# A change to a kernel

A Trainium2 kernel in Tile for eight cores. Each change is traced through the code before it is run; then its result is given, and at the end why.

## The inputs

From the reference program:

~~~python
D_MODEL = 1024
BATCH = 1
SEQ = 1024
DEPTH = 2
DEC_BATCH = 1
DEC_SEQ = 512
PAST_LEN = 128
GRID_W = 64
NA_HEADS = 8
NA_HEAD_DIM = 64
NA_WIN_ROWS = 8
NA_WIN_COLS = 16
NA_W = NA_HEADS * NA_HEAD_DIM
CONV_CH = 512
CONV_WIDTH = 31
MLA_HEADS = 8
MLA_NOPE = 64
MLA_ROPE = 32
MLA_V = 64
Q_LORA = 256
KV_LORA = 128
ROPE_THETA = 10000.0
ATTN_BLOCK = 128
MLA_W = MLA_HEADS * MLA_V
FNET_GROUPS = 4
FNET_GROUP_DIM = 128
FNET_W = FNET_GROUPS * FNET_GROUP_DIM
PLE_DIM = 256
EPS = 1e-6
N_EVEN = (DEPTH + 1) // 2
N_ODD = DEPTH // 2
EVEN_SPLITS = (NA_W, NA_W, NA_W, NA_W, CONV_CH, CONV_CH, CONV_CH)
ODD_SPLITS = (Q_LORA, KV_LORA, MLA_ROPE, MLA_W, FNET_W, FNET_W)
EVEN_IN = sum(EVEN_SPLITS)
ODD_IN = sum(ODD_SPLITS)
kernel_name = "hybrid_natten_conformer_mla_fnet_encoder"
_drawn_inputs = setup_float32
def setup_float32(seed: int = 0) -> dict:
    key = jax.random.key(0)
    ks = jax.random.split(key, 24)
    f32 = jnp.float32
    def nrm(k, shape, fan_in):
        return jax.random.normal(k, shape, f32) * (fan_in ** -0.5)
    def gain(k, shape):
        return 1.0 + 0.02 * jax.random.normal(k, shape, f32)
    return {
        "x_prompt": jax.random.normal(ks[0], (BATCH, SEQ, D_MODEL), f32),
        "x_sample": jax.random.normal(ks[1], (DEC_BATCH, DEC_SEQ, D_MODEL), f32),
        "p_prompt": jax.random.normal(ks[2], (DEPTH, BATCH, SEQ, PLE_DIM), f32),
        "p_sample": jax.random.normal(ks[3], (DEPTH, DEC_BATCH, DEC_SEQ, PLE_DIM), f32),
        "g_pre": gain(ks[4], (DEPTH, D_MODEL)),
        "g_post": gain(ks[5], (DEPTH, D_MODEL)),
        "w_ple": nrm(ks[6], (DEPTH, PLE_DIM, D_MODEL), PLE_DIM),
        "w_ple_gate": nrm(ks[7], (DEPTH, D_MODEL, D_MODEL), D_MODEL),
        "w_in_e": nrm(ks[8], (N_EVEN, D_MODEL, EVEN_IN), D_MODEL),
        "rpb": 0.1 * jax.random.normal(ks[9], (N_EVEN, NA_HEADS, 2 * NA_WIN_ROWS - 1, 2 * NA_WIN_COLS - 1), f32),
        "dw_w": nrm(ks[10], (N_EVEN, CONV_WIDTH, CONV_CH), CONV_WIDTH),
        "dw_b": 0.02 * jax.random.normal(ks[11], (N_EVEN, CONV_CH), f32),
        "cln_g": gain(ks[12], (N_EVEN, CONV_CH)),
        "cln_b": 0.02 * jax.random.normal(ks[13], (N_EVEN, CONV_CH), f32),
        "w_out_e": nrm(ks[14], (N_EVEN, NA_W + CONV_CH, D_MODEL), NA_W + CONV_CH),
        "w_in_o": nrm(ks[15], (N_ODD, D_MODEL, ODD_IN), D_MODEL),
        "q_norm_g": gain(ks[16], (N_ODD, Q_LORA)),
        "kv_norm_g": gain(ks[17], (N_ODD, KV_LORA)),
        "w_uq": nrm(ks[18], (N_ODD, Q_LORA, MLA_HEADS * (MLA_NOPE + MLA_ROPE)), Q_LORA),
        "w_ukv": nrm(ks[19], (N_ODD, KV_LORA, MLA_HEADS * (MLA_NOPE + MLA_V)), KV_LORA),
        "w_out_o": nrm(ks[20], (N_ODD, MLA_W + FNET_W, D_MODEL), MLA_W + FNET_W),
    }
def setup_float32(seed=0):
    import zlib
    import numpy as np
    out = dict(_drawn_inputs(seed))
    spreads = {}
    factors = {'g_post': 2.951,
     'rpb': 3.265,
     'cln_g': 3.467,
     'cln_b': 3.714,
     'q_norm_g': 8.0,
     'kv_norm_g': 8.0}
    for name, (base, spread) in spreads.items():
        noise = np.random.default_rng([zlib.crc32(name.encode()), seed]).standard_normal(out[name].shape)
        drawn = base * np.exp(spread * noise) if base else spread * noise
        out[name] = __import__('jax').numpy.asarray(drawn.astype(out[name].dtype))
    for name, factor in factors.items():
        out[name] = (out[name] * factor).astype(out[name].dtype)
    return out
def setup_inputs():
    return {k: jnp.asarray(v).astype(jnp.bfloat16) for k, v in setup_float32(0).items()}
~~~

## The kernel

This version passes the check below. Parts that the changes do not touch are left out, as marked.

~~~python
import numpy as np
from concourse import mybir, bass
F16 = mybir.dt.float16
BF = mybir.dt.bfloat16
F32 = mybir.dt.float32
AF = mybir.ActivationFunctionType
ALU = mybir.AluOpType
AX = mybir.AxisListType
EPS = 1e-6
GROUP = [list(range(8))]
A2A = "R p S f -> S p R f"
AG = "R p f -> S p R f"
C8 = ("core_a", "core_b", "hbm")
def input_shard_spec():
    return {
        "p_prompt": (None, None, C8, None),
        "p_sample": (None, None, C8, None),
        "rpb": (None, C8, None, None),
        "dw_w": (None, None, C8),
        "dw_b": (None, C8),
    }
def _masks():
# ... lines 23 to 27 left out
    for half in range(2):
# ... lines 29 to 31 left out
        for lo, n, kind in ((7, 9, "A"), (3, 12, "B"), (2, 9, "C"), (3, 9, "D")):
# ... lines 33 to 38 left out
            ok = np.broadcast_to(col & row, (4, 32, 18, 40)).reshape(128, 18, 40)[:, lo:lo + n]
            out.append(np.where(ok, 0.0, -60000.0).reshape(128, n * 40))
    return np.concatenate(out, 1).astype(np.float16)
def _consts():
    eye = np.eye(128, dtype=np.float16)
# ... lines 44 to 51 left out
    for k in range(65):
        ma[k, k] = 1
        if 0 < k < 64:
            ma[k, 128 - k] = 1
            mb[k, k] = -1
            mb[k, 128 - k] = 1
    return np.concatenate([eye, flip, e2, dft, ma, mb], 1).astype(np.float16)
def _seq_tables():
    out = []
    for S, n in ((1024, 128), (512, 64)):
        cols = np.arange(257) if S == 512 else np.concatenate([np.arange(257), 256 + np.arange(257)])
        t = 2 * np.pi * (np.outer(np.arange(S), cols) % S) / S
        tab = np.stack([np.cos(t), np.sin(t)]) / np.sqrt(S)
        out.append(tab.reshape(2, 8, n, len(cols)).transpose(0, 2, 1, 3).reshape(2 * n, 8 * len(cols)).astype(np.float16))
    sign = np.ones((256, 1), np.float32)
    sign[128:] = -1
    return out[0], out[1], sign
def _rope_tables():
    inv = 10000.0 ** (-np.arange(0, 32, 2) / 32)
    out = []
    for j in range(8):
        pos = np.concatenate([j * 128 + np.arange(128), j * 64 + np.arange(64)])
        ang = np.concatenate([inv, inv])[:, None] * pos[None, :]
        sgn = np.where(np.arange(32) < 16, -1.0, 1.0)[:, None]
        co, si = np.tile(np.cos(ang), (4, 1)), np.tile(np.sin(ang) * sgn, (4, 1))
        out.append(np.concatenate([co * 96 ** -0.5, si * 96 ** -0.5, co, si], 1))
    return np.concatenate(out, 0).astype(np.float16)
DBG = None
def kernel(tc, ins, outs):
    nc = tc.nc
    PE, ACT, DVE, POOL, SP = nc.tensor, nc.scalar, nc.vector, nc.gpsimd, nc.sync
    pid = nc.partition_id()
    def dbg(name, ap):
        if DBG is None or name not in DBG:
            return
        d = nc.dram_tensor("dbg_" + name, list(ap.shape), ap.dtype)
        SP.dma_start(out=d[:], in_=ap)
# ... lines 89 to 95 left out
    rpb_d = nc.dram_tensor("rpb_pad", [21 * 80], F16)
    with tc.sbuf_pool(name="main", bufs=1) as mp, \
            tc.sbuf_pool(name="work", bufs=2) as wk, \
            tc.psum_pool(name="psum", bufs=1) as pp:
        NB = {"m": 2, "s": 2, "t": 2, "o": 1, "f": 1}
        alt = [0]
        def ps(shape, dt=F32, tag=None):
            if tag is None:
                alt[0] ^= 1
                tag = "ms"[alt[0]]
            return pp.tile(shape, dt, tag=tag, name="ps_" + tag, bufs=NB[tag])
        def mm(out, lhsT, rhs, st=True, sp=True):
            PE.matmul(out, lhsT=lhsT, rhs=rhs, start=st, stop=sp)
        def tsc(eng, out, in0, s1, op0=ALU.mult, s2=None, op1=None):
            if s2 is None:
                eng.tensor_scalar(out=out, in0=in0, scalar1=s1, scalar2=None, op0=op0)
            else:
                eng.tensor_scalar(out=out, in0=in0, scalar1=s1, scalar2=s2, op0=op0, op1=op1)
        def tt(eng, out, a, b, op):
            eng.tensor_tensor(out=out, in0=a, in1=b, op=op)
        def stt(out, a, s, b, op0, op1):
            DVE.scalar_tensor_tensor(out=out, in0=a, scalar=s, in1=b, op0=op0, op1=op1)
        def act(out, in_, f, scale=1.0, bias=None, accum=None):
            kw = {}
            if bias is not None:
                kw["bias"] = bias
            if accum is not None:
                kw["accum_out"] = accum
            ACT.activation(out=out, in_=in_, func=f, scale=scale, **kw)
        ident = mp.tile([128, 128], F16, name="ident")
        gva = mp.tile([8, 128], BF, name="gva")
        consts = mp.tile([128, 128 + 64 + 130 + 256], F16, name="consts")
        flip, eye2, dftc = consts[:, 0:128], consts[:, 128:192], consts[:, 192:322]
        cma, cmb = consts[0:65, 322:450], consts[0:65, 450:578]
        gv = mp.tile([44, 128], BF, name="gv")
        dww = mp.tile([31, 64], BF, name="dww")
        rpb = mp.tile([15, 31], BF, name="rpb")
        SP.dma_start(out=ident[:], in_=consts_d[:, 0:128])
        ACT.dma_start(out=gva[:], in_=ins["g_pre"][0, :].rearrange("(k p) -> k p", p=128))
        DVE.memset(gv[:], 0.0)
        wout = mp.tile([128, 8, 1024], BF, name="wout", tag="wout")
        wg0 = mp.tile([128, 8, 1024], BF, name="wg0")
        negh = mp.tile([128, 6], F32, name="negh")
        ones = mp.tile([128, 128], F16, name="ones")
        warm = mp.tile([128, 1], F32, name="warm")
        POOL.memset(negh[:], -0.5)
        POOL.memset(ones[:], 1.0)
        act(warm[:], negh[:, 0:1], AF.Tanh)
        identb = mp.tile([128, 128], BF, name="identb")
        DVE.tensor_copy(identb[:], ident[:])
        gca = mp.tile([128, 8], F32, name="gca")
        pt = ps([128, 8], BF, "f")
        PE.transpose(pt[:], gva[:], identb[0:8, 0:8])
        DVE.tensor_copy(gca[:], pt[:])
        gcol = mp.tile([128, 44], F32, name="gcol")
        XT = mp.tile([128, 8, 192], F16, name="XT")
        PW = mp.tile([128, 2, 8, 192], F16, name="PW")
        CAT = mp.tile([128, 8, 192], F16, name="CAT")
        def rstd_cols(sq_of, nk, n, eps):
            pst = ps([128, 2], F32, "f")
            for c in range(2):
                for k in range(nk):
                    mm(pst[:, c:c + 1], sq_of(k)[:, c * 64:c * 64 + 128], ones[:, 0:1], k == 0, k == nk - 1)
            ms = wk.tile([128, 2], F32, name="ms")
            tsc(DVE, ms[:], pst[:], 1.0 / n, ALU.mult, eps, ALU.add)
            rs = wk.tile([128, 2], F32, name="rs")
            tt(POOL, rs[:], ms[:], negh[:, 0:2], ALU.pow)
            return rs
        def diag(rs):
            dg = wk.tile([128, 2, 128], F16, name="dg")
            for c in range(2):
                tsc(DVE, dg[:, c, :], ident[:], rs[:, c:c + 1])
            return dg
        def spread(dg, lo=0):
            pb = ps([128, 192], F32, "f")
            mm(pb[:, 0:128], ones[:, :], dg[:, 0, :])
            mm(pb[:, 128:192], ones[64:128, :], dg[64:128, 1, 64:128])
            rb = wk.tile([128, 192], F16, name="rb")
            ACT.copy(rb[lo:128], pb[lo:128])
            return rb
        def bcast(rs, lo=0):
            return spread(diag(rs), lo)
        def bcast2(r):
            dg = wk.tile([128, 4, 128], F16, name="dg2")
            pb = ps([128, 2, 192], F32, "f")
            for q in range(2):
                for c in range(2):
                    tsc(DVE, dg[:, 2 * q + c, :], ident[:], r[:, q, c:c + 1])
            for q in range(2):
                mm(pb[:, q, 0:128], ones[:, :], dg[:, 2 * q, :])
                mm(pb[:, q, 128:192], ones[64:128, :], dg[64:128, 2 * q + 1, 64:128])
            return pb
        def warmup(n):
            pw = ps([128, 128], F32, "o")
            for _ in range(n):
                mm(pw[:], ident[:], ident[:])
        def over(t, n, lo=0):
            return t[lo:128].rearrange("p (o f) -> p o f", o=1).to_broadcast([128 - lo, n, 192])
        with tc.sbuf_pool(name="early", bufs=1) as ep:
            p0cm = tc.sbuf_pool(name="p0", bufs=1, side="right")
            p0 = p0cm.__enter__()
            SG = ep.tile([128, 8, 384], F16, name="SG")
            RU = ep.tile([128, 8, 384], F16, name="RU")
            AU = ep.tile([64, 8, 192], F16, name="AU")
            BT = [ep.tile([128, n * 40], F16, name="bias%d" % i) for i, n in enumerate((9, 12, 9, 9) * 2)]
            wple0 = mp.tile([128, 2, 1024], BF, name="wple0", tag="wple")
            pTt = mp.tile([128, 2, 2, 192], F16, name="pTt")
            win = p0.tile([128, 8, 7, 64], BF, name="win")
            XTS = [p0.tile([128, 1024], BF, name="xt%d" % i) for i in range(4)]
            HS = [p0.tile([128, 1024], F16, name="h%d" % i) for i in range(3)]
            bg = [p0.tile([128, 18, 40], F16, name="bg%d" % h) for h in range(2)]
            msk = p0.tile([128, 2, 39 * 40], F16, name="msk")
            w3 = ins["w_in_e"][0, :, :].rearrange("(k p) (g c) -> p k g c", p=128, g=7)
            xts = {}
            def loadx(ti):
                src = ins["x_prompt"][0, ti * 128:(ti + 1) * 128, :] if ti < 8 else ins["x_sample"][0, (ti - 8) * 128:(ti - 7) * 128, :]
                xts[ti] = XTS[ti % 4]
                SP.dma_start(out=xts[ti][:], in_=src)
            def loadw(i, eng):
                eng.dma_start(out=win[:, :, i, :], in_=w3[:, :, (4, 5, 3, 6, 0, 1, 2)[i], bass.ds(pid * 64, 64)])
# ... lines 216 to 223 left out
            wf = p0.tile([128, 8, 448], F16, name="wf")
            def fold(lo, hi_, ks=range(8)):
                for k in ks:
                    tsc(DVE, wf[:, k, lo * 64:hi_ * 64], win[:, k, lo:hi_, :].rearrange("p g c -> p (g c)"), gca[:, k:k + 1])
            rp = p0.tile([21, 80], F16, name="rp")
            rt = rpb_d[:].rearrange("(a b) -> a b", b=80)
            zr = p0.tile([3, 80], F16, name="zr")
            DVE.memset(rp[:], 0.0)
            DVE.memset(zr[:], 0.0)
            U = p0.tile([128, 800], F16, name="U")
            DVE.memset(U[:], 0.0)
            QT = ep.tile([128, 24, 32], F16, name="QT")
            KT = ep.tile([128, 25, 40], F16, name="KT")
            VT = ep.tile([128, 25, 40], F16, name="VT")
# ... lines 238 to 241 left out
            def sq(ti, eng=None):
# ... lines 243 to 245 left out
                ss = wk.tile([128, 1], F32, name="ss", bufs=4)
# ... lines 247 to 250 left out
                rs = wk.tile([128, 1], F32, name="rsx", bufs=4)
# ... lines 252 to 254 left out
            def hs(ti):
                tsc(DVE, HS[ti % 3][:], xts[ti][:], pend[ti][:])
                if ti + 4 < 12:
                    loadx(ti + 4)
            def tr(ti):
                i = ti % 4
                if i == 0:
                    hTs[ti // 4] = p0.tile([128, 8, 512], F16, name="hT", bufs=3)
                for b in range(2):
                    pt = ps([128, 4, 128], F16, "t")
                    for k in range(4):
                        PE.transpose(pt[:, k, :], HS[ti % 3][:, (b * 4 + k) * 128:(b * 4 + k + 1) * 128], ident[:])
                    (ACT.copy if (b and i % 2 == 0) else DVE.tensor_copy)(hTs[ti // 4][:, b * 4:b * 4 + 4, i * 128:(i + 1) * 128], pt[:])
            def prep(ch):
                for i in range(4):
                    sq(ch * 4 + i)
                    hs(ch * 4 + i)
                    tr(ch * 4 + i)
            def proj(ch, m, w=128):
                pz = ps([w, 512], F32, "m")
                for k in range(8):
                    mm(pz[:], wf[:, k, m * 128:m * 128 + w], hTs[ch][:, k, :], k == 0, k == 7)
                return pz
            def glu(ch):
                pz = proj(ch, 0)
                th = wk.tile([64, 512], F16, name="th")
# ... lines 281 to 285 left out
                th2 = wk.tile([128, 512], F16, name="th2")
# ... lines 287 to 292 left out
            def qkv(ch):
                pz = proj(ch, 2)
                zr4 = pz[:].rearrange("p (r c) -> p r c", c=64)
                rows = slice(ch * 8, ch * 8 + 8)
                for hf in range(2):
                    act(QT[hf * 64:hf * 64 + 64, rows, :], zr4[0:64, :, hf * 32:hf * 32 + 32], AF.Copy, 0.125)
                    DVE.tensor_copy(KT[hf * 64:hf * 64 + 64, rows, :], zr4[64:128, :, hf * 24:hf * 24 + 40])
                pz = proj(ch, 3, 64)
                zr4 = pz[:].rearrange("p (r c) -> p r c", c=64)
                for hf in range(2):
                    ACT.copy(VT[hf * 64:hf * 64 + 64, rows, :], zr4[:, :, hf * 24:hf * 24 + 40])
            def conv(base, n, lo, w):
                pc = ps([128, n], F32, "m")
                for i in range(16):
                    mm(pc[:], Wm[:, 2 * i:2 * i + 2, :].rearrange("p a c -> p (a c)"), U[:, base + 1 + i:base + 1 + i + n], i == 0, i == 15)
                for a in range(2):
                    act(SG[64:128, :, lo + a:lo + w:2], pc[a * 64:a * 64 + 64, :].rearrange("p (j f) -> p j f", j=8), AF.Identity, 1.0, dwb[a * 64:a * 64 + 64, :])
            VK = ep.tile([120, 2, 11, 64], F16, name="VK")
            starts = [0, 3, 6, 9, 4, 7, 10, 13, 16, 19, 22]
            def vchunks(lo, n):
                for hf in range(2):
                    pt = ps([120, 8, 64], F16, "t")
                    for i in range(n):
                        s0 = starts[lo + i]
                        PE.transpose(pt[:, i, :], VT[hf * 64:hf * 64 + 64, s0:s0 + 3, :].rearrange("p a b -> p (a b)"), ident[hf * 64:hf * 64 + 64, hf * 64:hf * 64 + 64])
                    DVE.tensor_copy(VK[:, hf, lo:lo + n, :], pt[:, 0:n, :])
            tiles = [(t, hf) + rest for t, *rest in [(0, 0, 0, 9, 0, (0, 1, 2)), (1, 4, 0, 12, 1, (0, 1, 2, 3)), (2, 8, 4, 12, 1, (4, 5, 6, 7)), (3, 12, 7, 9, 2, (5, 6, 7)),
                     (4, 16, 16, 9, 0, (8, 9, 10)), (5, 20, 16, 9, 3, (8, 9, 10))] for hf, rest in ((0, tuple(rest)), (1, tuple(rest)))]
            def na_a(t, hf, q0, k0, nr, bt, chunks):
                hp = slice(hf * 64, hf * 64 + 64)
                n = nr * 40
                S = ps([128, n], F32, "s")
                mm(S[:], QT[hp, q0:q0 + 4, :].rearrange("p a b -> p (a b)"), KT[hp, k0:k0 + nr, :].rearrange("p a b -> p (a b)"))
                sc = wk.tile([128, 480], F32, name="sc", bufs=3)
                mx = wk.tile([128, 1], F32, name="mx", bufs=3)
                DVE.tensor_tensor_reduce(out=sc[:, 0:n], in0=S[:], in1=BT[hf * 4 + bt][:], scale=1.0, scalar=-3.0e38, op0=ALU.add, op1=ALU.max, accum_out=mx[:])
                nm = wk.tile([128, 1], F32, name="nm", bufs=3)
                tsc(DVE, nm[:], mx[:], -1.0)
                P = wk.tile([128, 480], F16, name="P", bufs=3)
                sm = wk.tile([128, 1], F32, name="sm", bufs=3)
                act(P[:, 0:n], sc[:, 0:n], AF.Exp, 1.0, nm[:], sm[:])
                return P, sm
            def na_b(P, sm, t, hf, q0, k0, nr, bt, chunks):
                ri = wk.tile([128, 1], F32, name="ri", bufs=3)
                DVE.reciprocal(ri[:], sm[:])
                dgn = wk.tile([128, 128], F16, name="dgn", bufs=3)
# ... lines 339 to 343 left out
                PT = wk.tile([120, 4, 128], F16, name="PT", bufs=3)
                ACT.copy(PT[:, 0:nk, :], pT[:])
                O = ps([64, 128], F32, "o")
# ... lines 347 to 349 left out
                    def vw(x, o):
                        return x[0:64, 2 * t:2 * t + 2, o:o + 128].rearrange("p j (r c) -> p j r c", c=64)[:, :, :, hf * 32:hf * 32 + 32]
# ... lines 352 to 357 left out
            def run(tls, flush=False):
                for tl in tls:
                    prev.append((na_a(*tl), tl))
                    if len(prev) > 2:
                        c0, t0 = prev.pop(0)
                        na_b(*c0, *t0)
                while flush and prev:
                    c0, t0 = prev.pop(0)
                    na_b(*c0, *t0)
            loads = tc.manual_schedule(engines={mybir.EngineType.SP})
            loads.__enter__()
            with tc.manual_schedule(engines={mybir.EngineType.DVE, mybir.EngineType.Pool, mybir.EngineType.PE, mybir.EngineType.Activation}):
# ... lines 370 to 420 left out
                wpd = p0.tile([128, 34], F32, name="wpd")
# ... lines 422 to 424 left out
                cf = p0.tile([128, 16, 2], F16, name="cf")
# ... lines 426 to 429 left out
                Wm = p0.tile([128, 32, 64], F16, name="Wm")
# ... lines 431 to 439 left out
            for i, (nm_, n) in enumerate((("x_prompt", 128), ("x_sample", 64))):
                xo.append(ep.tile([n, 1024], BF, name="xo%d" % i))
                SP.dma_start(out=xo[i][:], in_=ins[nm_][0, bass.ds(pid * n, n), :])
            for i, (nm_, n) in enumerate((("p_prompt", 128), ("p_sample", 64))):
                po.append(mp.tile([n, 2, 256], BF, name="po%d" % i))
                SP.dma_start(out=po[i][:], in_=ins[nm_][:, 0, :, :].rearrange("i t f -> t i f"))
            SP.dma_start(out=wple0[:], in_=ins["w_ple"][0, :, :].rearrange("(k p) d -> p k d", p=128))
            for hf in range(2):
                for b in range(2):
                    SP.dma_start(out=wout[hf * 64:hf * 64 + 64, 4 * b:4 * b + 4, :], in_=ins["w_out_e"][0, hf * 512 + b * 256:hf * 512 + b * 256 + 256, :].rearrange("(h p) d -> p h d", p=64))
            def big(dst, src, k0, k1):
                SP.dma_start(out=dst[:, k0:k1, :], in_=src[k0 * 128:k1 * 128, :].rearrange("(k p) d -> p k d", p=128))
            for b in range(4):
# ... lines 453 to 457 left out
            dwb = mp.tile([128, 1], F32, name="dwb")
# ... lines 459 to 481 left out
            with tc.collective(replica_groups=GROUP, shared_outs=[RU[64:128]], sems=1) as cc:
                cc.remote_dma_broadcast_einops(RU[64:128], SG[64:128], remote_sem=cc.sems[0], rearrange=A2A)
                cc.wait_inc(cc.sems[0], 16, acquire=[RU[64:128]])
            run(tiles[2:8])
            hi = slice(64, 128)
            ru = RU[hi, :, 0:192]
            usq = ep.tile([128, 8, 192], BF, name="usq", tag="usq")
# ... lines 489 to 494 left out
            mv = wk.tile([128, 2, 2], F32, name="mv")
            tsc(DVE, mv[:], pst[:], 1.0 / 512)
            m2t = wk.tile([128, 2], F32, name="m2t")
            tt(DVE, m2t[:], mv[:, 0, :], mv[:, 0, :], ALU.mult)
            var = wk.tile([128, 2], F32, name="var")
            tt(DVE, var[:], mv[:, 1, :], m2t[:], ALU.subtract)
            v2 = wk.tile([128, 2], F32, name="v2")
            tsc(DVE, v2[:], var[:], EPS, ALU.add)
            rsl = wk.tile([128, 2], F32, name="rsl")
            tt(POOL, rsl[:], v2[:], negh[:, 0:2], ALU.pow)
            nmr = wk.tile([128, 2], F32, name="nmr")
# ... lines 506 to 511 left out
            wios = [wp_.tile([128, 1952], BF, name="wio%d" % k) for k in range(8)]
            for k in range(5):
                SP.dma_start(out=wios[k][:], in_=ins["w_in_o"][0, k * 128:(k + 1) * 128, :])
            wuq = wp_.tile([128, 2, 768], BF, name="wuq")
            wukv = wp_.tile([128, 1024], BF, name="wukv")
            rope = wp_.tile([128, 4, 192], F16, name="rope")
            vchunks(8, 3)
            run(tiles[8:12], True)
            ln = ep.tile([128, 8, 192], F16, name="ln")
            lt = ep.tile([128, 8, 192], F16, name="lt", tag="usq")
# ... lines 522 to 533 left out
            with tc.manual_schedule(engines={mybir.EngineType.Pool}):
                with tc.collective(replica_groups=GROUP, shared_outs=[CAT[0:64]], sems=1) as cc:
                    cc.remote_dma_broadcast_einops(CAT[0:64], AU[:], remote_sem=cc.sems[0], rearrange=A2A)
                    cc.wait_inc(cc.sems[0], 16, acquire=[CAT[0:64]])
                for t in (*wios[5:8], wukv, wuq[:, 0, :], rope[:, 0, :]):
                    POOL.tensor_copy(t[0:1, 0:1], AU[0:1, 0, 0:1])
# ... lines 540 to 553 left out
            def ptr(l):
                for i, n in enumerate((128, 64)):
                    pt = ps([128, 2, n], BF, "t")
                    for k in range(2):
                        PE.transpose(pt[:, k, :], po[i][:, l, k * 128:(k + 1) * 128], identb[0:n, 0:n])
                    (ACT.copy if l == 0 else DVE.tensor_copy)(pTt[:, l, :, i * 128:i * 128 + n], pt[:])
            ptr(0)
            warmup(14)
            def pple(l, wple, m2):
                pt = ps([128, 2, 192], F32, "t")
                for m in range(2):
                    for k in range(2):
                        mm(pt[:, m, :], wple[:, k, (m2 * 2 + m) * 128:(m2 * 2 + m + 1) * 128], pTt[:, l, k, :], k == 0, k == 1)
                act(PW[:, l, m2 * 2:m2 * 2 + 2, :], pt[:], AF.Copy, 0.5)
            dbg("CAT", CAT[:]); dbg("XT", XT[:]); dbg("PW", PW[:])
        def pair(m2, w, src, tag="m"):
            pt = ps([128, 2, 192], F32, tag)
            for m in range(2):
                for k in range(8):
                    mm(pt[:, m, :], w[:, k, (m2 * 2 + m) * 128:(m2 * 2 + m + 1) * 128], src[:, k, :], k == 0, k == 7)
            return pt
        def over2(rb):
            return rb[:].rearrange("p (o f) -> p o f", o=1).to_broadcast([128, 2, 192])
        def outproj(pts, w, cat, korder, ks, m2s=range(4)):
            for m2 in m2s:
                for m in range(2):
                    for k in ks:
                        mm(pts[m2][:, m, :], w[:, k, (m2 * 2 + m) * 128:(m2 * 2 + m + 1) * 128], cat[:, k, :], k == korder[0] and m == 0, k == korder[7] and m == 1)
        def tail(l, pts, wg, x, eps, fill, post):
            OG = lp.tile([128, 8, 192], F16, name="OG")
            SQ = lp.tile([128, 8, 192], BF, name="SQ")
            for m2 in range(4):
                pt = pts[m2]
                act(SQ[:, m2 * 2:m2 * 2 + 2, :], pt[:], AF.Square)
                for m in range(2):
                    c = 8 + l * 8 + m2 * 2 + m
                    tsc(DVE, OG[:, m2 * 2 + m, :], pt[:, m, :], gcol[:, c:c + 1])
            fill(0)
            pst = ps([128, 2], F32, "f")
            for k in range(8):
                for c in range(2):
                    mm(pst[:, c:c + 1], SQ[:, k, c * 64:c * 64 + 128], ones[:, 0:1], k == 0 and c == 0, k == 7 and c == 1)
            ms = wk.tile([128, 2], F32, name="ms")
            tsc(DVE, ms[:], pst[:], 1.0 / 1024, ALU.mult, eps, ALU.add)
            rs = wk.tile([128, 2], F32, name="rs")
            tt(POOL, rs[:], ms[:], negh[:, 0:2], ALU.pow)
            fill(1)
            warmup(6)
            rb = bcast(rs)
            warmup(10)
            X1 = lp.tile([128, 8, 192], F16, name="X1")
            X2 = mp.tile([128, 8, 192], F16, name="X2_%d" % l)
            for m2 in range(4):
                sl = slice(m2 * 2, m2 * 2 + 2)
                tt(DVE, X1[:, sl, :], OG[:, sl, :], over2(rb), ALU.mult)
                tt(DVE, X1[:, sl, :], X1[:, sl, :], x[:, sl, :], ALU.add)
            for m2 in range(4):
                sl = slice(m2 * 2, m2 * 2 + 2)
                th = wk.tile([128, 2, 192], F16, name="thg")
                pt = pair(m2, wg, X1, "ms"[m2 % 2])
                act(th[:], pt[:], AF.Tanh, 0.5)
                xp = wk.tile([128, 2, 192], F16, name="xp")
                tt(DVE, xp[:], X1[:, sl, :], PW[:, l, sl, :], ALU.add)
                tt(DVE, th[:], th[:], PW[:, l, sl, :], ALU.mult)
                tt(DVE, X2[:, sl, :], xp[:], th[:], ALU.add)
                post(m2, X2)
            dbg("X2_%d" % l, X2[:])
            return X2
        with tc.sbuf_pool(name="late", bufs=1, reuse_waits="tile") as lp:
            wple1 = mp.tile([128, 2, 1024], BF, name="wple1", tag="wple")
            SP.dma_start(out=wple1[:], in_=ins["w_ple"][1, :, :].rearrange("(k p) d -> p k d", p=128))
            SQK = lp.tile([96, 8, 384], F16, name="SQK")
            RQK = lp.tile([97, 8, 384], F16, name="RQK")
            tps = lp.tile([128, 8, 514], F16, name="tps")
            tss = lp.tile([64, 8, 257], F16, name="tss")
            sgn = lp.tile([128, 1], F32, name="sgn")
            SV = lp.tile([128, 8, 130], F16, name="SV")
            RV = lp.tile([128, 8, 130], F16, name="RV")
            SF = lp.tile([128, 8, 130], F16, name="SF")
            RF = lp.tile([128, 8, 130], F16, name="RF")
            SC = lp.tile([128, 8, 64], F16, name="SC")
            RC = lp.tile([128, 8, 64], F16, name="RC")
            SCs = lp.tile([64, 8, 64], F16, name="SCs")
            RCs = lp.tile([64, 8, 64], F16, name="RCs")
            POOL.memset(SV[:], 1.0)
            POOL.memset(SF[:], 0.0)
            mpad = lp.tile([128, 12, 97], F16, name="mpad")
            POOL.memset(mpad[:], 0.0)
            POOL.memset(RQK[96:97, :, 192:384], 1.0)
            SGO = lp.tile([128, 8, 192], F16, name="SGO")
            if True:
                krw = lp.tile([128, 8, 64], BF, name="krw")
                wqp = lp.tile([128, 2, 8, 32], BF, name="wqp")
                wqr = lp.tile([128, 2, 8, 32], BF, name="wqr")
                HG = lp.tile([128, 8, 192], F16, name="HG")
                SQ1 = lp.tile([128, 8, 192], BF, name="SQ1")
                def post0(m2, X2):
                    act(SQ1[:, 2 * m2:2 * m2 + 2, :], X2[:, 2 * m2:2 * m2 + 2, :], AF.Square)
                    for k in (2 * m2, 2 * m2 + 1):
                        tsc(DVE, HG[:, k, :], X2[:, k, :], gcol[:, k:k + 1])
                def fill0(i):
                    for m2 in (2 * i, 2 * i + 1):
                        pple(0, wple0, m2)
                    if i == 1:
                        ptr(1)
# ... lines 659 to 679 left out
                def zproj(out, wsl):
                    for k in range(8):
                        mm(out, wsl(k), HG[:, k, :], k == 0, k == 7)
                pst = ps([128, 3, 2], F32, "f")
                def stat(q, fn, nk):
                    for k in range(nk):
                        for c in range(2):
                            mm(pst[:, q, c:c + 1], fn(k)[:, c * 64:c * 64 + 128], ones[:, 0:1], q == 0 and k == 0 and c == 0, q == 2 and c == 1)
# ... lines 688 to 696 left out
                sqq = wk.tile([128, 2, 192], BF, name="sqq")
                act(sqq[:], pq[:], AF.Square)
                sqk = wk.tile([128, 192], BF, name="sqk")
                act(sqk[:], pkv[:], AF.Square)
                cqg = wk.tile([128, 2, 192], F16, name="cqg")
                for m in range(2):
                    tsc(DVE, cqg[:, m, :], pq[:, m, :], gcol[:, 24 + m:25 + m])
                ckg = wk.tile([128, 192], F16, name="ckg")
# ... lines 705 to 707 left out
                v3 = wk.tile([128, 3, 2], F32, name="v3")
                tsc(DVE, v3[:, 0, :], pst[:, 0, :], 1.0 / 1024, ALU.mult, EPS, ALU.add)
                e2 = wk.tile([128, 2], F32, name="e2")
# ... lines 711 to 713 left out
                r3 = wk.tile([128, 3, 2], F32, name="r3")
# ... lines 715 to 720 left out
                def fin(g):
                    zproj(pfin[g // 2][:, g % 2, :], lambda k: wios[k][:, 928 + g * 128:1056 + g * 128])
# ... lines 723 to 728 left out
                kt = wk.tile([32, 2, 192], F16, name="kt")
# ... lines 730 to 734 left out
                cqn = wk.tile([128, 2, 192], F16, name="cqn")
                tt(DVE, cqn[:], cqg[:], pqk[:, 0:1, :].to_broadcast([128, 2, 192]), ALU.mult)
                ckn = wk.tile([128, 192], F16, name="ckn")
                tt(DVE, ckn[:], ckg[:], pqk[:, 1, :], ALU.mult)
                fin(2)
                def qrope(g):
                    pt = ps([128, 2, 192])
                    for j, wr in enumerate((wqp, wqr)):
                        for k in range(2):
                            mm(pt[:, j, :], wr[:, k, 4 * g:4 * g + 4, :].rearrange('p a b -> p (a b)'), cqn[:, k, :], k == 0, k == 1)
                    ra = wk.tile([128, 2, 192], F16, name="ra")
                    tt(DVE, ra[:], pt[:], rope[:, 0:2, :], ALU.mult)
                    for e in range(4):
                        sl = slice(e * 32, e * 32 + 32)
                        tt(POOL if e % 2 else DVE, SQK[64:96, 4 * g + e, 0:192], ra[sl, 0, :], ra[sl, 1, :], ALU.add)
                def qnope(hp):
                    pt = ps([64, 2, 192])
                    for e in range(2):
                        for k in range(2):
                            h0 = (2 * hp + e) * 96
                            mm(pt[:, e, :], wuq[:, k, h0:h0 + 64], cqn[:, k, :], k == 0, k == 1)
                    act(SQK[0:64, 2 * hp:2 * hp + 2, 0:192], pt[:], AF.Copy, 96 ** -0.5)
                def knope(hp, eng):
                    pt = ps([64, 2, 192])
                    for e in range(2):
                        h0 = (2 * hp + e) * 128
                        mm(pt[:, e, :], wukv[:, h0:h0 + 64], ckn[:])
                    eng(SQK[0:64, 2 * hp:2 * hp + 2, 192:384], pt[:])
# ... lines 763 to 771 left out
                DVE.tensor_copy(SQK[64:96, :, 192:384], kt[:, 0:1, :].to_broadcast([32, 8, 192]))
                knope(1, ACT.copy)
                knope(2, DVE.tensor_copy)
                knope(3, ACT.copy)
                fin(3)
                wukv4 = wukv[:].rearrange("p (h c) -> p h c", c=128)
                with tc.collective(replica_groups=GROUP, shared_outs=[RQK[0:96]], sems=1) as cc:
                    cc.remote_dma_broadcast_einops(RQK[0:96], SQK[:], remote_sem=cc.sems[0], rearrange=A2A)
                    cc.wait_inc(cc.sems[0], 16, acquire=[RQK[0:96]])
                for lo, n, co in ((0, 128, 0), (128, 64, 65)):
                    pt = ps([n, 8, 64])
                    mm(pt[:], ckn[:, lo:lo + n], wukv4[:, :, 64:128])
                    ACT.copy(SV[0:n, :, co:co + 64], pt[:])
                with tc.collective(replica_groups=GROUP, shared_outs=[RV[:]], sems=1) as cc:
                    cc.remote_dma_broadcast_einops(RV[:], SV[:], remote_sem=cc.sems[0], rearrange=A2A)
                    cc.wait_inc(cc.sems[0], 16, acquire=[RV[:]])
                FIN = lp.tile([128, 4, 192], F16, name="FIN", tag="X1")
                for b in range(2):
                    tt(DVE, FIN[:, b * 2:b * 2 + 2, :], pfin[b][:], over2(r1), ALU.mult)
                zdve.__exit__(None, None, None)
                for lo, n, co in ((0, 128, 0), (128, 64, 65)):
                    for b in range(2):
                        pf = ps([n, 4, 65])
                        for g in range(2):
                            mm(pf[:, 2 * g:2 * g + 2, :].rearrange("p a b -> p (a b)"), FIN[:, 2 * b + g, lo:lo + n], dftc)
                        ACT.copy(SF[0:n, 4 * b:4 * b + 4, co:co + 65], pf[:])
                with tc.collective(replica_groups=GROUP, shared_outs=[RF[:]], sems=1) as cc:
                    cc.remote_dma_broadcast_einops(RF[:], SF[:], remote_sem=cc.sems[0], rearrange=A2A)
                    cc.wait_inc(cc.sems[0], 16, acquire=[RF[:]])
                SF2 = lp.tile([65, 8, 192], F16, name="SF2", tag="HG")
                RF2 = lp.tile([65, 8, 192], F16, name="RF2", tag="SQ1")
                qs = lp.tile([96, 8, 64], F16, name="qs")
                POOL.tensor_copy(qs[:], RQK[0:96, :, 128:192])
                gp = {}
                def gates(b, m):
# ... lines 807 to 809 left out
                    o = 416 + (b * 2 + m) * 128 if b < 2 else 1440 + (b * 2 + m - 4) * 128
                    zproj(pt[:, m, :], lambda k: wios[k][:, o:o + 128])
                    if m == 0:
                        return
                    gz = wk.tile([128, 2, 192], F16, name="gz")
                    tt(DVE, gz[:], pt[:], over2(r1), ALU.mult)
                    th = wk.tile([128, 2, 192], F16, name="thg")
                    act(th[:], gz[:], AF.Tanh, 0.5)
                    tt(POOL, th[:], th[:], gz[:], ALU.mult)
                    tt(POOL, SGO[:, 2 * b:2 * b + 2, :], th[:], gz[:], ALU.add)
                def rowmax(q, i, keys):
                    nmx = []
                    for kk in keys:
                        S = ps([128, 512], F32, "s")
                        mm(S[:], q, kk)
                        nm = wk.tile([128, 1], F32, name="nmx", bufs=6)
                        DVE.tensor_reduce(out=nm[:], in_=S[:], axis=AX.X, op=ALU.max, negate=True)
                        nmx.append(nm)
                    if len(nmx) == 2:
                        tt(DVE, mpad[:, i, 96:97], nmx[0][:], nmx[1][:], ALU.min)
                    else:
                        DVE.tensor_copy(mpad[:, i, 96:97], nmx[0][:])
                def maxrow(i0, dst):
                    pm = ps([97, 4, 128], F32, "f")
                    for i in range(4):
                        mm(pm[:, i, :], mpad[:, i0 + i, :], ident[:])
                    ACT.copy(dst, pm[96:97, :, :].rearrange("p a b -> p (a b)").rearrange("p (a b) -> p a b", b=dst.shape[-1]))
                def scan(u, i):
                    if u < 2:
                        R = u * 4 + i
                        rowmax(RQK[0:96, R, 0:128], R, [RQK[0:96, 4 * b:4 * b + 4, 192:320] for b in range(2)])
                    else:
                        rowmax(qs[:, 2 * i:2 * i + 2, :].rearrange('p a b -> p (a b)'), 8 + i, [RQK[0:96, :, 320:384]])
                def mrow(u):
                    maxrow(u * 4, RQK[96:97, 4 * u:4 * u + 4, 0:128] if u < 2 else RQK[96:97, :, 128:192])
                def probs(u, kcs):
                    w, qq, ks = (128, RQK[0:97, 4 * u:4 * u + 4, 0:128], slice(192, 320)) if u < 2 else (64, RQK[0:97, :, 128:192], slice(320, 384))
                    for kc in kcs:
                        S = ps([w, 512], F32, "m")
                        mm(S[:], RQK[0:97, kc, ks], qq)
                        act(PTm[u % 2][0:w, kc, :], S[:], AF.Exp)
                def norm(dst, O, w):
                    ri = wk.tile([128, 4], F32, name="ri4")
                    DVE.reciprocal(ri[0:w], O[:, :, 64])
                    tt(DVE, dst, O[:, :, 0:64], ri[0:w].rearrange("p (a o) -> p a o", o=1).to_broadcast([w, 4, 64]), ALU.mult)
                Os = [None]
                def pv(u, qhs, iss):
                    w, co = (128, 0) if u < 2 else (64, 65)
                    for qh in qhs:
                        if iss[0] == 0:
                            Os[0] = ps([w, 4, 65], F32, "f" if u == 2 and qh == 1 else "o")
                        O = Os[0]
                        for i in iss:
                            lo = i * 128 if u < 2 else (qh * 4 + i) * 64
                            for kc in range(8):
                                mm(O[:, i, :], PTm[u % 2][0:w, kc, lo:lo + w], RV[0:w, kc, co:co + 65], kc == 0, kc == 7)
                        if iss[-1] == 3:
                            norm((SC if u < 2 else SCs)[:, 4 * qh:4 * qh + 4, :], O, w)
                def sdft(u):
                    pt = ps([65, 257], F32, "t")
                    for R in range(8):
                        if u < 2:
                            mm(pt[:], RF[:, R, 0:65], tps[:, R, u * 257:u * 257 + 257], R == 0, R == 7)
                        else:
                            mm(pt[:], RF[0:64, R, 65:130], tss[:, R, :], R == 0, R == 7)
# ... lines 875 to 878 left out
                    n = a.shape[-1]
                    ACT.copy(a, pt[:, 0:256].rearrange("p (a b) -> p a b", b=n))
                    act(b, pt[:, 256:0:-1].rearrange("p (a b) -> p a b", b=n), AF.Identity, sgn[0:65, :])
                def send(dst, src):
                    with tc.collective(replica_groups=GROUP, shared_outs=[dst[:]], sems=1) as cc:
                        cc.remote_dma_broadcast_einops(dst[:], src[:], remote_sem=cc.sems[0], rearrange=A2A)
                        cc.wait_inc(cc.sems[0], 16, acquire=[dst[:]])
                mla = tc.manual_schedule(engines={mybir.EngineType.DVE, mybir.EngineType.Activation})
                mla.__enter__()
                gates(0, 0)
# ... lines 889 to 903 left out
                mlcm = tc.sbuf_pool(name="mla", bufs=1, side="right", reuse_waits="tile")
                ml = mlcm.__enter__()
                PTm = [ml.tile([128, 8, 512], F16, name="PTm%d" % i) for i in range(2)]
                CAT2 = ml.tile([128, 8, 192], F16, name="CAT2")
                probs(0, (0, 1))
                scan(1, 2)
                pple(1, wple1, 0)
                probs(0, (2, 3))
# ... lines 912 to 924 left out
                probs(1, (2, 3))
                scan(2, 3)
                send(RF2, SF2)
                pv(0, (0,), (1,))
                probs(1, (4, 5))
                pv(0, (0,), (2,))
                mrow(2)
# ... lines 932 to 942 left out
                    tt(DVE, CAT2[:, 4 + 2 * b:6 + 2 * b, :], pt[:], SGO[:, 4 + 2 * b:6 + 2 * b, :], ALU.mult)
                for i in range(4):
                    probs(2, (2 * i, 2 * i + 1))
                    pv(1, (1,), (i,))
                send(RC, SC)
                pts = [ps([128, 2, 192], F32, "ssmm"[i]) for i in range(4)]
                outproj(pts, wout, CAT2, korder, korder[0:4], (0, 1))
                pv(2, (0, 1), (0, 1, 2, 3))
                mla.__exit__(None, None, None)
                send(RCs, SCs)
                zpool.__exit__(None, None, None)
                outproj(pts, wout, CAT2, korder, korder[0:4], (2, 3))
                for b in range(2):
                    pt = ps([128, 2, 192], F16, "t")
                    for m in range(2):
                        hp = 2 * b + m
                        PE.transpose(pt[:, m, 0:128], RC[:, 2 * hp:2 * hp + 2, :].rearrange('p a b -> p (a b)'), ident[:])
                        PE.transpose(pt[:, m, 128:192], RCs[:, 2 * hp:2 * hp + 2, :].rearrange('p a b -> p (a b)'), ident[0:64, 0:64])
                    tt(DVE, CAT2[:, 2 * b:2 * b + 2, :], pt[:], SGO[:, 2 * b:2 * b + 2, :], ALU.mult)
                outproj(pts, wout, CAT2, korder, korder[4:8])
                dbg("CAT2", CAT2[:])
                OT = ml.tile([128, 2, 768], BF, name="OT")
                G = [lp.tile([128, 8, 768], BF, name="G0", tag="tps"), mp.tile([128, 8, 768], BF, name="G1", tag="wout")]
                def post1(m2, X3):
                    if m2 % 2 == 0:
                        return
                    b = m2 // 2
                    pt = ps([128, 4, 128], F16, "t")
                    for k in range(4):
                        PE.transpose(pt[:, k, :], X3[:, 4 * b + k, 0:128], ident[:])
                    ACT.copy(OT[:, b, 0:512], pt[:].rearrange("p a b -> p (a b)"))
                    pt = ps([64, 4, 128], F16, "t")
                    for k in range(4):
                        PE.transpose(pt[:, k, :], X3[:, 4 * b + k, 128:192], ident[:])
                    DVE.tensor_copy(OT[0:64, b, 512:768], pt[:, 0:2, :].rearrange("p a b -> p (a b)"))
                    ACT.copy(OT[64:128, b, 512:768], pt[:, 2:4, :].rearrange("p a b -> p (a b)"))
                    with tc.collective(replica_groups=GROUP, shared_outs=[G[b][:]], sems=1) as cc:
                        cc.remote_dma_broadcast_einops(G[b][:], OT[:, b, :], remote_sem=cc.sems[0], repeat=AG)
                        cc.wait_inc(cc.sems[0], 16, acquire=[G[b][:]])
                    SP.dma_start(out=outs[0][0, :, b * 512:b * 512 + 512].rearrange("(r p) d -> p r d", p=128), in_=G[b][:, :, 0:512])
                    for e in range(2):
                        ACT.dma_start(out=outs[1][0, :, b * 512 + e * 256:b * 512 + e * 256 + 256].rearrange("(r p) d -> p r d", p=64), in_=G[b][e * 64:e * 64 + 64, :, 512:768])
                tail(1, pts, wg0, X2, 4 * EPS, lambda i: warmup(5), post1)
                order.__exit__(None, None, None)
                mlcm.__exit__(None, None, None)
~~~

## The check

Each version is built for the chip and then run in the instruction-level simulator with its race detector on. The run must end, and the outputs must be finite and agree with the reference within bounds. A version can fail by a data race, a semaphore race, a deadlock, NaN or inf, wrong values, a read of memory that it has not written, or a refusal by the build. The simulator fills memory that was never written with NaN and refuses most reads of bytes that still belong to an earlier tile. Tile gives a tile its slot at its first write; tiles of one tag take their slots in the order in which the code first writes them, while other ready work may be reordered; a deadlock over slots is found when the kernel is built. The race detector takes semaphore waits and drains, with what follows from them, as order. Queue order serves between TensorE's matmuls and transposes, except in the row-tile case below; on another engine it does not order a compute instruction's write after an earlier compute instruction's read, whatever the distance. It also counts as data races, when nothing orders them, two engines on one PSUM bank and 32-partition quadrant, reads included; two matmuls from different row tiles of one tiling mode into one bank and quadrant; and two Pool instructions in which different Q7 cores both read or both write the same 16 partitions, the cores being counted from each operand's start partition. A wait on an engine's compute instruction covers its earlier compute instructions. Most reads of SBUF or PSUM bytes last written under another tensor's name are refused, padding included.

## Change 1, to the kernel above

~~~diff
--- before.py
+++ after.py
@@ -1,5 +1,6 @@
 import numpy as np
 from concourse import mybir, bass
+from concourse.libnrt import TRN2_NUM_CORES_PER_NODE, PhysicalAddress, get_dma_mask_from_physical, logical_to_physical_core_id
 F16 = mybir.dt.float16
 BF = mybir.dt.bfloat16
 F32 = mybir.dt.float32
@@ -961,27 +962,49 @@
                     tt(DVE, CAT2[:, 2 * b:2 * b + 2, :], pt[:], SGO[:, 2 * b:2 * b + 2, :], ALU.mult)
                 outproj(pts, wout, CAT2, korder, korder[4:8])
                 dbg("CAT2", CAT2[:])
-                OT = ml.tile([128, 2, 768], BF, name="OT")
-                G = [lp.tile([128, 8, 768], BF, name="G0", tag="tps"), mp.tile([128, 8, 768], BF, name="G1", tag="wout")]
+                OTP = [ml.tile([128, 256], BF, name="OTP%d" % i) for i in range(4)]
+                OTS = [ml.tile([128, 256], BF, name="OTS%d" % i) for i in range(2)]
+                GP = [ml.tile([128, 8, 256], BF, name="GP%d" % i) for i in range(4)]
+                GS = [ml.tile([128, 8, 256], BF, name="GS%d" % i) for i in range(2)]
+                def gather(cc, recv, moves):
+                    for arm in tc.SwitchCoreId([mybir.EngineType.Pool], n=4 * TRN2_NUM_CORES_PER_NODE):
+                        rank = arm.logical % 8
+                        phys = [logical_to_physical_core_id(arm.logical - rank + r, arm.node_id_4 & 1, trn_type="TRN2") for r in range(8)]
+                        mask = 0xFFFF
+                        for p in phys:
+                            mask &= get_dma_mask_from_physical(phys[rank], p)
+                        engs = [e for e in range(16) if mask >> e & 1][:8]
+                        assert len(engs) == 8
+                        pas = [PhysicalAddress.from_phys(p) for p in phys]
+                        n = 8 // len(moves)
+                        tr = []
+                        for i, (dst, src) in enumerate(moves):
+                            tr.append(bass.RemoteDMATransfer(
+                                dma_engine_mask=sum(1 << e for e in engs[i * n:i * n + n]), src=src[:],
+                                dst=bass.Dst(dst[:, rank, :], rid=pas[0].rid, pnc=pas[0].pnc, write_sem=recv.sem),
+                                tell=[bass.Dst(rid=pa.rid, pnc=pa.pnc, write_sem=recv.sem) for pa in pas[1:]]))
+                        cc.remote_dma_fused(tr)
+                    cc.wait_inc(recv, 64, acquire=[dst[:] for dst, _ in moves])
                 def post1(m2, X3):
-                    if m2 % 2 == 0:
-                        return
+                    pt = ps([128, 2, 128], F16, "t")
+                    for k in range(2):
+                        PE.transpose(pt[:, k, :], X3[:, 2 * m2 + k, 0:128], ident[:])
+                    ACT.copy(OTP[m2][:], pt[:].rearrange("p a b -> p (a b)"))
+                    moves = [(GP[m2], OTP[m2])]
                     b = m2 // 2
-                    pt = ps([128, 4, 128], F16, "t")
-                    for k in range(4):
-                        PE.transpose(pt[:, k, :], X3[:, 4 * b + k, 0:128], ident[:])
-                    ACT.copy(OT[:, b, 0:512], pt[:].rearrange("p a b -> p (a b)"))
-                    pt = ps([64, 4, 128], F16, "t")
-                    for k in range(4):
-                        PE.transpose(pt[:, k, :], X3[:, 4 * b + k, 128:192], ident[:])
-                    DVE.tensor_copy(OT[0:64, b, 512:768], pt[:, 0:2, :].rearrange("p a b -> p (a b)"))
-                    ACT.copy(OT[64:128, b, 512:768], pt[:, 2:4, :].rearrange("p a b -> p (a b)"))
-                    with tc.collective(replica_groups=GROUP, shared_outs=[G[b][:]], sems=1) as cc:
-                        cc.remote_dma_broadcast_einops(G[b][:], OT[:, b, :], remote_sem=cc.sems[0], repeat=AG)
-                        cc.wait_inc(cc.sems[0], 16, acquire=[G[b][:]])
-                    SP.dma_start(out=outs[0][0, :, b * 512:b * 512 + 512].rearrange("(r p) d -> p r d", p=128), in_=G[b][:, :, 0:512])
-                    for e in range(2):
-                        ACT.dma_start(out=outs[1][0, :, b * 512 + e * 256:b * 512 + e * 256 + 256].rearrange("(r p) d -> p r d", p=64), in_=G[b][e * 64:e * 64 + 64, :, 512:768])
-                tail(1, pts, wg0, X2, 4 * EPS, lambda i: warmup(5), post1)
+                    if m2 % 2:
+                        pt = ps([64, 4, 128], F16, "o")
+                        for k in range(4):
+                            PE.transpose(pt[:, k, :], X3[:, 4 * b + k, 128:192], ident[:])
+                        DVE.tensor_copy(OTS[b][0:64, :], pt[:, 0:2, :].rearrange("p a b -> p (a b)"))
+                        ACT.copy(OTS[b][64:128, :], pt[:, 2:4, :].rearrange("p a b -> p (a b)"))
+                        moves.append((GS[b], OTS[b]))
+                    gather(cc, cc.sems[m2], moves)
+                    SP.dma_start(out=outs[0][0, :, m2 * 256:m2 * 256 + 256].rearrange("(r p) d -> p r d", p=128), in_=GP[m2][:])
+                    if m2 % 2:
+                        for e in range(2):
+                            ACT.dma_start(out=outs[1][0, :, b * 512 + e * 256:b * 512 + e * 256 + 256].rearrange("(r p) d -> p r d", p=64), in_=GS[b][e * 64:e * 64 + 64, :, :])
+                with tc.collective(replica_groups=GROUP, shared_outs=[g[:] for g in GP + GS], sems=4) as cc:
+                    tail(1, pts, wg0, X2, 4 * EPS, lambda i: warmup(5), post1)
                 order.__exit__(None, None, None)
                 mlcm.__exit__(None, None, None)
~~~

### Trace

1. The diff in order, without judgement.
 - Import hunk: adds `TRN2_NUM_CORES_PER_NODE`, `PhysicalAddress`, `get_dma_mask_from_physical` and `logical_to_physical_core_id`.
 - Buffers: `OT`, `G0` (lp tag "tps") and `G1` (mp tag "wout") go. In `ml` come four `OTP` of 512 B per partition, two `OTS` of 512 B, four `GP` of 4096 B and two `GS` of 4096 B.
 - `gather`: a Pool switch on core id that issues `remote_dma_fused`, then `cc.wait_inc(recv, 64, ...)`.
 - `post1`: works on every m2, with PSUM tags "t" and "o", a gather, and output DMAs of 256 columns.
 - The collective: one around the whole `tail`, with `sems=4`, in place of one per half.

2. Shapes in `post1`. At m2=0, `PE.transpose(pt[:, k, :], X3[:, 2 * m2 + k, 0:128], ident[:])` covers chunks 0 and 1, and `OTP[0]` holds 256 columns. At m2=1 it covers chunks 2 and 3, and the sample part takes chunks 0 to 3 with b=0. At m2=3 it covers chunks 6 and 7, and the sample part takes 4 to 7 with b=1. `X2[:, sl, :]` for m2 is written before `post(m2, X2)`, so every chunk exists. `OTS[b][0:64]` takes two chunks of 128 columns, `OTS[b][64:128]` the other two. The output slices `m2 * 256` and `b * 512 + e * 256` tile 1024 columns once. The layout closes.

3. PSUM. `pts` holds both "s" and both "m" slots until `tail` reads them. Afterwards `pair` alternates "m" and "s". The new sample transposes use "o", which has one slot. Its previous users are `warmup` and `pv`, whose tiles are complete by then; the two new "o" tiles (m2=1 and 3) are each read by DVE and then ACT before the next first write. Can DVE and ACT meet in that bank on one quadrant? `DVE.tensor_copy(OTS[b][0:64, :], pt[:, 0:2, :]...)` and the ACT copy of `pt[:, 2:4, :]` both read partitions 0 to 63 of one bank. They are two engines within one PSUM tensor, and Tile serialises any same-bank pair of two engines within a tensor. The pair is ordered.

4. Operand legality. The F16 transpose output matches its F16 input. The Trainium skill says that a transpose of 2-byte elements writes aligned pairs; runs of 128 elements at unit step satisfy that. ACT and DVE write BF into SBUF. GpSimd touches no PSUM here. Remote DMA reads SBUF `OTP` and writes SBUF `GP`. Legal.

5. Space. The `ml` tiles replaced are 3072 B of `OT`; the new ones are 4·512 + 2·512 + 6·4096 = 27648 B, so growth is 24576 B. "tps" shrinks from 12288 B to 8224 B, which returns 4064 B. `wiocm.__exit__` stands above these tiles, and the pool it closes is the one holding `wios` (8·3904 B); the lines that open and close it are left out. The total cannot be formed from the printed lines, and no overflow follows.

6. Semaphore counts. For m2=0, `moves` has one entry, so n = 8 and one transfer uses 8 DMA engines. If each engine posts one increment, each rank contributes 8 at every receiver, and eight ranks give 64. For m2=1, n = 4 with two transfers: 4 + 4 = 8 per rank, again 64. The constant 64 agrees in both cases. Each m2 has its own `cc.sems[m2]`, used once, so no wait is met by another gather's increments. `assert len(engs) == 8` depends on routing masks not shown; nothing printed contradicts it.

7. Who receives the increments? `dst=bass.Dst(dst[:, rank, :], rid=pas[0].rid, pnc=pas[0].pnc, write_sem=recv.sem)` raises the semaphore of core 0 of the group. `tell=[bass.Dst(rid=pa.rid, ...) for pa in pas[1:]]` raises those of cores 1 to 7, and names no memory. Every core's wait can therefore reach 64, and no hang follows.

8. Who receives the data? Question: does every core's `GP` get its eight rows?
 - The only memory destination in a transfer is `dst[:, rank, :]` at `pas[0]`. `pas[0]` is the physical address of r=0, the same core whatever the sender's rank.
 - First trip, sender rank 0: row 0 of `GP[0]` on core 0 is written. Middle trip, rank 3: row 3 on core 0. Last, rank 7: row 7 on core 0.
 - Core 0 holds all eight rows. On cores 1 to 7 no instruction writes any byte of `GP` or `GS`, not even their own row.
 - The removed `remote_dma_broadcast_einops(G[b][:], OT[:, b, :], ..., repeat=AG)` delivered the data to every core of the group.

9. Are those bytes read on cores 1 to 7? `SP.dma_start(out=outs[0][0, :, m2 * 256:...], in_=GP[m2][:])` stands outside any branch on core id; the `SwitchCoreId` loop closes inside `gather`. So each core loads its own `GP[0]` into its own output after its semaphore reaches 64. The same holds for `GS[b]` through `ACT.dma_start`. `acquire` in the wait orders the read; it stores nothing.

10. What do those bytes hold on core 1? The tile lies in a pool that reuses space, so they are either bytes of an earlier tile or bytes never written, which the simulator fills with NaN. Most reads of bytes last written under another name are refused. Either form is first met at the `GP[0]` output DMA at m2=0, on every schedule. The escape would be that only core 0's reads and outputs count; the lines that would show how outputs are collected are not printed.

11. Remaining places. Can a remote write land on core 0 while earlier tiles of those bytes are live? `shared_outs=[g[:] for g in GP + GS]` covers all six tiles, and the collective opens before `tail`, so readiness is announced for the whole set. Source reuse: each `OTP` and `OTS` tile is written once and sent once, so no write follows a send's read. The crossbar-transpose warning about remote writes does not bite, since the printed transposes here are TensorE ones.

12. Weighing. Layout, PSUM, counts and semaphores close. What stands is step 8: seven of eight cores are told that data arrived but are sent none, and each then reads `GP` and `GS`. The forecast is a read of unwritten or foreign bytes at the first `outs[0]` DMA on cores 1 to 7, with NaN in the output as the near alternative. The doubt left is whether anything beyond core 0 is examined.

Verdict before the run: it reads memory that it has not written, or goes out of bounds (chance of passing: 30 in 100).

### Result

The version read memory that it had not written, or went out of bounds.

~~~text
concourse.bass_interp.WorkerFailure: Worker process crashed during simulation: 3 (exit code 1), 4 (exit code 1), 6 (exit code 1), 7 (exit code 1), 8 (exit code 1)
Worker 3 raised RuntimeError: Attempt to read data for sbuf tensor GP0_2462 (id: 313) accessed memory that's potentially conflicting with
- wio3_1039 (line 513, id: 168)
- wio4_1040 (line 513, id: 169)
~~~

## Why change 1 failed

Another version passed the same check. Against the failing version:

~~~diff
--- before.py
+++ after.py
@@ -906,6 +906,8 @@
                 ml = mlcm.__enter__()
                 PTm = [ml.tile([128, 8, 512], F16, name="PTm%d" % i) for i in range(2)]
                 CAT2 = ml.tile([128, 8, 192], F16, name="CAT2")
+                GP = [ml.tile([128, 8, 256], BF, name="GP%d" % i) for i in range(4)]
+                GS = [ml.tile([128, 8, 256], BF, name="GS%d" % i) for i in range(2)]
                 probs(0, (0, 1))
                 scan(1, 2)
                 pple(1, wple1, 0)
@@ -926,6 +928,8 @@
                 probs(1, (2, 3))
                 scan(2, 3)
                 send(RF2, SF2)
+                for g in (GP[0], GP[1], GS[0]):
+                    POOL.memset(g[:], 0.0)
                 pv(0, (0,), (1,))
                 probs(1, (4, 5))
                 pv(0, (0,), (2,))
@@ -944,6 +948,8 @@
                     tt(DVE, CAT2[:, 4 + 2 * b:6 + 2 * b, :], pt[:], SGO[:, 4 + 2 * b:6 + 2 * b, :], ALU.mult)
                 for i in range(4):
                     probs(2, (2 * i, 2 * i + 1))
+                    if i < 3:
+                        DVE.memset((GP[2], GP[3], GS[1])[i][:], 0.0)
                     pv(1, (1,), (i,))
                 send(RC, SC)
                 pts = [ps([128, 2, 192], F32, "ssmm"[i]) for i in range(4)]
@@ -964,8 +970,6 @@
                 dbg("CAT2", CAT2[:])
                 OTP = [ml.tile([128, 256], BF, name="OTP%d" % i) for i in range(4)]
                 OTS = [ml.tile([128, 256], BF, name="OTS%d" % i) for i in range(2)]
-                GP = [ml.tile([128, 8, 256], BF, name="GP%d" % i) for i in range(4)]
-                GS = [ml.tile([128, 8, 256], BF, name="GS%d" % i) for i in range(2)]
                 def gather(cc, recv, moves):
                     for arm in tc.SwitchCoreId([mybir.EngineType.Pool], n=4 * TRN2_NUM_CORES_PER_NODE):
                         rank = arm.logical % 8
~~~

The reader is an output DMA on a core that was told of data but sent none. Each transfer has one memory destination, `dst=bass.Dst(dst[:, rank, :], rid=pas[0].rid, pnc=pas[0].pnc, write_sem=recv.sem)`, which is the group's core 0 for every sender. `tell=[... for pa in pas[1:]]` only raises semaphores. So on cores 1 to 7 the count declared by `cc.wait_inc(recv, 64, ...)` arrives, and `SP.dma_start(..., in_=GP[m2][:])`, outside the core switch, reads a `GP[0]` that nothing there wrote. Its slot holds bytes last written as `wio3` and `wio4`. The deciding rule, from the check and the message, is that most reads of bytes last written under another tensor's name are refused, this output DMA's read of `GP[0]` included. The removed `remote_dma_broadcast_einops` had filled every core's `G[b]`.

In the repair, `POOL.memset(g[:], 0.0)` and `DVE.memset(...)` write all six tiles under their own names; the declarations move up so that this is possible. Delivery still goes to core 0 alone, so cores 1 to 7 now store zeros. That silences the check. Since that version passes, the comparison likely does not use those outputs. Without such a refusal, by the code, cores 1 to 7 of the failing version would store stale bytes, and core 0's rows are unaffected (not run).

On a chip. Only the checker objects to this; by the code and the pages no harm to the result on a chip follows (not run).

The trace in hindsight. The forecast was right, by the true cause. Step 8 decided it, with steps 9 and 10 carrying it to the read of `GP[0]`, the tensor that the message names.

Two side statements are false. Step 3: "Its previous users are `warmup` and `pv`" omits `na_b`, whose `O = ps([64, 128], F32, "o")` uses that tag too. Step 11: "each `OTP` and `OTS` tile is written once"; each `OTS[b]` is written twice, by DVE and by ACT, both before its send. Neither changes the finding.

The byte sums and the count of 64 recount correctly; the one engine, one increment premise was a guess, and the passing version keeps 64. The doubt about other cores' outputs is settled as far as the passing version's zeros go. Why workers 2 and 5 are missing is not shown.

To carry over. When a broadcast is replaced by transfers with one memory destination plus semaphore-only notices, list for each core which bytes it receives, and check every later read that runs on all cores against that list.
